# A change to a kernel

A Trainium2 kernel in Tile. Each change is traced through the code before it is run; then its result is given, and at the end why.

## The inputs

From the reference program:

~~~python
D_MODEL = 2048
BATCH = 1
SEQ = 256
DEPTH = 1
DEC_BATCH = 8
DEC_SEQ = 1
PAST_LEN = 2048
PAGE_SIZE = 128
H_A = 8
CH_A = D_MODEL // (2 * H_A)
W_A = H_A * CH_A
CHUNK = 128
H_B = 8
DK_B = D_MODEL // (2 * H_B)
DV_B = DK_B
W_B = H_B * DV_B
RET_CHUNK = 128
ROPE_THETA = 10000.0
IN_COLS = 2 * W_A + 4 * W_B
N_MEM = 256
H_X = 4
DH_X = D_MODEL // H_X
D_FF = 4 * D_MODEL
EPS = 1e-6
kernel_name = "hymba_gmlp_retnet_memxattn_step"
_first_inputs = setup_inputs
_narrow_inputs = setup_inputs
~~~

The reference program's inputs, by name, type and shape:

~~~text
x_prompt: float32 [1, 256, 2048]
x_sample: float32 [8, 1, 2048]
mem_prompt: float32 [1, 256, 2048]
cache_mem_k: float32 [1, 8, 256, 4, 512]
cache_mem_v: float32 [1, 8, 256, 4, 512]
state_ret: float32 [1, 8, 8, 128, 128]
norm1_g: float32 [1, 2048]
w_in: float32 [1, 2048, 6144]
sgu_norm_g: float32 [1, 1024]
sgu_w_s: float32 [1, 8, 128, 128]
sgu_b: float32 [1, 8, 128]
ret_gn_g: float32 [1, 1024]
w_out: float32 [1, 2048, 2048]
norm2_g: float32 [1, 2048]
mem_norm_g: float32 [1, 2048]
w_cq: float32 [1, 2048, 2048]
w_ck: float32 [1, 2048, 2048]
w_cv: float32 [1, 2048, 2048]
w_co: float32 [1, 2048, 2048]
norm3_g: float32 [1, 2048]
w_ff1: float32 [1, 2048, 8192]
w_ff2: float32 [1, 8192, 2048]
final_norm_g: float32 [2048]
~~~

## The kernel

This version passes the check below. Parts that the changes do not touch are left out, as marked.

~~~python
from collections import deque
import concourse.bass as bass
import concourse.tile as tile
from concourse import mybir
F32 = mybir.dt.float32
F32R = mybir.dt.float32r
AF = mybir.ActivationFunctionType
ALU = mybir.AluOpType
AX = mybir.AxisListType.X
T = 264
TOK = ((8, 128), (136, 128), (0, 8))
EPS = 1e-6
NSLOT = 26
N_RAW = 5
N_CAST = 4
PF = 6
NWARM = 4
FINE = 3
LEAD = 2
KV_AHEAD = 3
GELU_C = 0.7978845608028654
XSCALE = 512.0 ** -0.5
G_N1, G_SGU, G_GN, G_N2, G_MEM, G_N3, G_FIN = 0, 16, 24, 32, 48, 64, 80
GAMMA = [1.0 - 2.0 ** (-5 - h) for h in range(8)]
R4 = range(4)
def build(tc, I, O):
    cst = tc.tile_pool(name="cst", bufs=1)
    wpool = tc.tile_pool(name="wpool", bufs=1)
    spool = tc.tile_pool(name="spool", bufs=1)
    tpool = tc.tile_pool(name="tpool", bufs=1)
    psum = tc.tile_pool(name="psum", bufs=1, space=bass.MemoryType.PSUM)
    with cst as cst, wpool as wpool, spool as spool, tpool as tpool, psum as psum:
        with tc.manual_schedule():
            _emit(tc, cst, wpool, spool, tpool, psum, I, O)
def _emit(tc, cst, wpool, spool, tpool, psum, I, O):
    nc = tc.nc
    pe, act, dve, gp, sp = nc.tensor, nc.scalar, nc.vector, nc.gpsimd, nc.sync
    def slot(shape, name, dt=F32):
        return spool.tile(shape, dt, name=name, tag="s", bufs=NSLOT)
    def t264(name="t"):
        return tpool.tile([128, T], F32, name=name, tag="t", bufs=9)
    def t264r(name):
        return tpool.tile([128, T], F32R, name=name, tag="t", bufs=9)
    def small(n, name):
        return tpool.tile([128, n], F32, name=name, tag="sm", bufs=24)
    def half(name, dt=F32):
        return tpool.tile([128, 512], dt, name=name, tag="hf", bufs=3)
    def bank(shape, name):
        return psum.tile(shape, F32, name=name, tag="mm", bufs=5)
    def misc(shape, name):
        return psum.tile(shape, F32, name=name, tag="ms", bufs=3)
    S = {}
    def open_pool(key):
        S[key + "_cm"] = tc.tile_pool(name=key, bufs=1)
        S[key] = S[key + "_cm"].__enter__()
    def close_pool(key):
        S.pop(key)
        S.pop(key + "_cm").__exit__(None, None, None)
    cmat = cst.tile([128, 272], F32, name="cmat")
    ident, trilt = cmat[:, 0:128], cmat[:, 128:256]
    kdec = cmat[:, 256:272]
    gcol = cst.tile([128, 96], F32, name="gcol")
    ones = cst.tile([128, 256], F32, name="ones")
    neghalf = cst.tile([128, 4], F32, name="neghalf")
    sel = cst.tile([128, 8], F32R, name="sel")
    w00 = cst.tile([8, 8], F32, name="w00")
    halfgn = cst.tile([128, 8], F32, name="halfgn")
    def gain(base, k):
        return gcol[:, base + k:base + k + 1]
    def rsqrt(out, in_, n):
        gp.tensor_tensor(out=out, in0=in_, in1=neghalf[0:in_.shape[0], 0:n], op=ALU.pow)
    def transpose(out, in_):
        p = in_.shape[0]
        pe.transpose(out, in_, ident[0:p, 0:p])
    def split(hi, lo, src, scale=None):
        if scale is None:
            act.copy(hi, src)
            dve.tensor_tensor(out=lo, in0=src, in1=hi.bitcast(F32), op=ALU.subtract)
        else:
            act.activation(hi, src, AF.Copy, scale=scale)
            dve.scalar_tensor_tensor(out=lo, in0=src, scalar=scale, in1=hi.bitcast(F32),
                                     op0=ALU.mult, op1=ALU.subtract)
    chunks, started = [], []
    def group_last(w, opnd, evict):
        st = {}
        def mm(ci, hi, lo):
# ... lines 87 to 89 left out
            for m in R4:
                ps = bank([128, T], "acc")
                for i in range(8):
# ... lines 93 to 95 left out
                    b = l[:, i % 2, m * 128:(m + 1) * 128]
                    pe.matmul(ps[:], lhsT=a, rhs=xh, start=(i == 0), stop=False)
                    pe.matmul(ps[:], lhsT=a, rhs=xl, start=False, stop=False)
                    pe.matmul(ps[:], lhsT=b, rhs=xh, start=False, stop=(i == 7))
                if m == 3:
                    S["st4"].early()
# ... lines 102 to 104 left out
        for ci in R4:
            chunks.append(dict(src=w[ci], mm=mm, ci=ci, pre=None, post=None))
    def group_act(w, nk, opnd, evict, pre=None, rot=0, n=T):
        st = {}
        def mm(ci, hi, lo):
# ... lines 110 to 112 left out
            if len(started) < FINE:
                started.append(1)
                turns.sort(key=lambda t: t[1])
            for j, (m, k) in enumerate(turns):
                i = 2 * ci + k
                xh, xl = opnd((i + rot) % nk)
                a = hi[:, k, m * 128:(m + 1) * 128]
                b = lo[:, k, m * 128:(m + 1) * 128]
                ps = st["ps"][m][:]
                pe.matmul(ps, lhsT=a, rhs=xh, start=(i == 0), stop=False)
                pe.matmul(ps, lhsT=a, rhs=xl, start=False, stop=False)
                pe.matmul(ps, lhsT=b, rhs=xh, start=False, stop=(i == nk - 1))
                if j % 2:
                    yield
        for ci in range(nk // 2):
            chunks.append(dict(
                src=w[(ci + rot // 2) % (nk // 2)], mm=mm, ci=ci, pre=pre[ci] if pre and ci in pre else None,
                post=(lambda: evict(st["ps"])) if ci == nk // 2 - 1 else None))
    def group_mem(w, opnd, evict):
        st = {}
        def mm(ci, hi, lo):
            if ci == 0:
                st["ps"] = [bank([128, 512], "acc") for _ in range(2)]
            for tq in range(2):
                for k in range(2):
                    kt = 2 * ci + k
                    mh, ml = opnd(kt)
                    a = mh[:, tq * 128:(tq + 1) * 128]
                    b = ml[:, tq * 128:(tq + 1) * 128]
                    ps = st["ps"][tq][:]
                    pe.matmul(ps, lhsT=a, rhs=hi[:, k, :], start=(kt == 0), stop=False)
                    pe.matmul(ps, lhsT=a, rhs=lo[:, k, :], start=False, stop=False)
                    pe.matmul(ps, lhsT=b, rhs=hi[:, k, :], start=False, stop=(kt == 15))
                    yield
        for ci in range(8):
            chunks.append(dict(src=w[ci], mm=mm, ci=ci, pre=None,
                               post=(lambda: evict(st["ps"])) if ci == 7 else None))
    tasks, chains = [], []
    stores = deque()
    now = [0]
    def defer(gen, delay=1, front=False, lane=None):
        e = [now[0] + delay, gen, lane]
        if front:
            tasks.insert(0, e)
        else:
            tasks.append(e)
    def chain(gen, delay=1):
        chains.append([now[0] + delay, gen, None])
    def store(dst, src, delay=10):
        stores.append((now[0] + delay, dst, src))
    def advance(e):
        try:
            e[0] = now[0] + (next(e[1]) or 3)
            return True
        except StopIteration:
            return False
    def run_point():
        for e in list(chains):
            if e[0] <= now[0] and not advance(e):
                chains.remove(e)
        used = set()
        for e in tasks:
            if e[2] is not None:
                if e[2] in used:
                    continue
                used.add(e[2])
            if e[0] <= now[0]:
                if not advance(e):
                    tasks.remove(e)
                break
        while stores and stores[0][0] <= now[0]:
            _, dst, src = stores.popleft()
            sp.dma_start(out=dst, in_=src)
    def flush():
        while chains or tasks or stores:
            now[0] += 1
            run_point()
    class Stats:
        def __init__(self, n=T):
            self.n = n
            self.acc = tpool.tile([128, n], F32, name="sq", tag="sq", bufs=2)
            self.first, self.tail, self.ps = True, None, None
        def square(self, x):
            if self.first:
                act.activation(self.acc[:], x, AF.Square)
                self.first = False
                return None
            t = t264("sqt")
            act.activation(t[:, 0:self.n], x, AF.Square)
            return t
        def add(self, t):
            if t is not None:
                dve.tensor_tensor(out=self.acc[:], in0=self.acc[:], in1=t[:, 0:self.n], op=ALU.add)
        def early(self, tok=TOK):
            self.ps = [misc([128, 128], "msq") for _ in tok]
            for p, (c0, _) in zip(self.ps, tok):
                pe.matmul(p[:], lhsT=self.acc[:, c0:c0 + 128], rhs=ones[:, 0:128], start=True, stop=False)
        def column(self, tok=TOK):
            n = len(tok)
            v = small(3, "msv")
            if self.ps is not None:
                for i, (c0, _) in enumerate(tok):
                    pe.matmul(self.ps[i][:], lhsT=self.tail[:, c0:c0 + 128], rhs=ones[:, 0:128],
                              start=False, stop=True)
                    dve.tensor_scalar(out=v[:, i:i + 1], in0=self.ps[i][:, 0:1], scalar1=EPS, scalar2=None,
                                      op0=ALU.add)
            else:
                ps = misc([128, 3, 128], "msq")
                parts = [self.acc] + ([self.tail] if self.tail is not None else [])
                for i, (c0, _) in enumerate(tok):
                    for j, a in enumerate(parts):
                        pe.matmul(ps[:, i, :], lhsT=a[:, c0:c0 + 128], rhs=ones[:, 0:128],
                                  start=(j == 0), stop=(j == len(parts) - 1))
                dve.tensor_scalar(out=v[:, 0:n], in0=ps[:, 0:n, 0], scalar1=EPS, scalar2=None, op0=ALU.add)
            self.col = small(3, "msr")
            rsqrt(self.col[:, 0:n], v[:, 0:n], n)
        def spread(self, out, tok=TOK):
            ps = misc([128, self.n], "rsb")
            ds = []
            for i, (c0, n) in enumerate(tok):
                d = tpool.tile([128, 128], F32, name="dg", tag="ex", bufs=3)
                if i == 1:
                    act.activation(d[0:n, 0:n], ident[0:n, 0:n], AF.Copy, scale=self.col[0:n, i:i + 1])
                else:
                    dve.tensor_scalar(out=d[0:n, 0:n], in0=ident[0:n, 0:n], scalar1=self.col[0:n, i:i + 1],
                                      scalar2=None, op0=ALU.mult)
                ds.append(d)
            for d, (c0, n) in zip(ds, tok):
                pe.matmul(ps[:, c0:c0 + n], lhsT=ones[0:n, 128:256], rhs=d[0:n, 0:n], start=True, stop=True)
            if out is None:
                return ps
            act.copy(out, ps[:])
        def finish(self, key):
            self.column()
            yield 4
            r = tpool.tile([128, T], F32, name="rstd", tag="rstd", bufs=2)
            self.spread(r[:])
            S[key] = r
    def opnd_of(tiles):
        return lambda kt: (tiles[kt // 4][0][:, kt % 4, :], tiles[kt // 4][1][:, kt % 4, :])
    open_pool("rpool")
    dve.memset(ones[:, 0:128], 1.0 / 2048)
    dve.memset(ones[:, 128:256], 1.0)
    dve.memset(neghalf[:], -0.5)
    warm = small(1, "warm")
    act.copy(warm[:], ones[:, 0:1])
    hT = [slot([128, 4, T], f"hT{g}") for g in R4]
    def load_x(s, k0=0, k1=4):
        sp.dma_start(out=hT[s][:, k0:k1, :], in_=I["xT"][:, s, k0:k1, :])
    w0 = wpool.tile([128, 2, 512], F32, name="w", tag="w", bufs=N_RAW)
    def load_w0(k):
        sp.dma_start(out=w0[:, k, :], in_=chunks[0]["src"][:, k, :])
    def keep_warm(count):
        for _ in range(count):
            wm = bank([128, 256], "wm")
            pe.matmul(wm[:], lhsT=ones[:, 128:256], rhs=ones[:], start=True, stop=True)
    keep_warm(NWARM)
    A = [(slot([128, 4, T], "xh", F32R), slot([128, 4, T], "xl", F32R)) for _ in R4]
    st1 = Stats()
    def prep_x(s, ks=R4):
        for k in ks:
            split(A[s][0][:, k, :], A[s][1][:, k, :], hT[s][:, k, :], gain(G_N1, 4 * s + k))
    def square_x(s, ks=R4):
        for k in ks:
            x = hT[s][:, k, :]
            if s == 3 and k >= 2:
                t = t264("sqt")
                act.activation(t[:], x, AF.Square)
                if st1.tail is None:
                    st1.tail = t
                else:
                    dve.tensor_tensor(out=st1.tail[:], in0=st1.tail[:], in1=t[:], op=ALU.add)
            elif s == 0 and k == 0:
                gp.tensor_tensor(out=st1.acc[:], in0=x, in1=x, op=ALU.mult)
            else:
                t = t264("sqt")
                gp.tensor_tensor(out=t[:], in0=x, in1=x, op=ALU.mult)
                gp.tensor_tensor(out=st1.acc[:], in0=st1.acc[:], in1=t[:], op=ALU.add)
    def late_loads():
        sp.dma_start(out=cmat[:], in_=I["c_mat"])
        S["rope"] = slot([128, 2, T], "rope")
        sp.dma_start(out=S["rope"][:], in_=I["c_rope"].rearrange("p (a t) -> p a t", a=2))
    def clear():
        zt = half("zt")
        dve.memset(zt[:], 0.0)
        S["kq"] = [S["rpool"].tile([128, 256], F32R, name="kq", tag="kq", bufs=2) for _ in range(2)]
        yield
        for i in range(2):
            act.copy(S["kq"][i][:], zt[:, 0:256])
        dve.tensor_tensor(out=sel[:], in0=ident[:, 0:8], in1=ident[:, 32:40], op=ALU.add)
        act.activation(halfgn[:], gcol[:, G_GN:G_GN + 8], AF.Copy, scale=0.5)
    def sgu_loads():
        S["bbc"] = slot([128, 8, 128], "bbc")
        sp.dma_start(out=S["bbc"][:].rearrange("p h i -> p (h i)"),
                     in_=I["sgu_b"].rearrange("o h i -> (o h i)").partition_broadcast(128))
        S["gbc"] = slot([8, 1024], "gbc")
        sp.dma_start(out=S["gbc"][:], in_=I["sgu_norm_g"].rearrange("o f -> (o f)").partition_broadcast(8))
        sp.dma_start(out=w00[:], in_=I["w00"].partition_broadcast(8))
        S["wst"] = slot([128, 8, 128], "wst")
        sp.dma_start(out=S["wst"][:], in_=I["wsT"])
    def tables():
        r = tpool.tile([128, T], F32, name="rstd", tag="rstd", bufs=2)
        st1.spread(r[:])
        S["rs1"] = r
        tab = slot([128, 4, T], "tab")
        for a in range(2):
            dve.tensor_tensor(out=tab[:, a, :], in0=S["rope"][:, a, :], in1=r[:], op=ALU.mult)
        dve.tensor_scalar(out=tab[:, 2:4, :], in0=tab[:, 0:2, :], scalar1=128.0 ** -0.5, scalar2=None, op0=ALU.mult)
        S["tab"] = tab
    def normed(ps):
        z = [t264("z") for _ in R4]
        for m in R4:
            dve.tensor_tensor(out=z[m][:], in0=ps[m][:], in1=S["rs1"][:], op=ALU.mult)
        return z
    def gelu2(z, out):
# ... lines 328 to 331 left out
        for m in R4:
            dve.tensor_scalar(out=w[m][:], in0=w[m][:], scalar1=0.044715, scalar2=1.0, op0=ALU.mult, op1=ALU.add)
            gp.tensor_tensor(out=w[m][:], in0=w[m][:], in1=z[m][:], op=ALU.mult)
        yield 4
# ... lines 336 to 338 left out
        for m in R4:
            dve.scalar_tensor_tensor(out=out(m), in0=w[m][:], scalar=1.0, in1=z[m][:], op0=ALU.add, op1=ALU.mult)
        yield
    def ev_vA(g):
        def ev(ps):
            z = normed(ps)
            ge = slot([128, 4, T], "ge")
            if g == 0:
                sgu_loads()
                S["vn"] = [slot([128, 1024], "vn0"), slot([128, 1024], "vn1"), slot([8, 1024], "vns")]
                S["vsum"] = [small(2, "vsum") for _ in range(3)]
            def natural():
                for i, (c0, n) in enumerate(TOK):
                    tp = misc([n, 512], "tp")
                    for m in R4:
                        transpose(tp[:, m * 128:(m + 1) * 128], ge[:, m, c0:c0 + n])
                    act.activation(S["vn"][i][:, g * 512:(g + 1) * 512], tp[:], AF.Copy, scale=0.5,
                                   accum_out=S["vsum"][i][0:n, g:g + 1])
                    yield
            def gen():
                yield from gelu2(z, lambda m: ge[:, m, :])
                defer(natural(), 1)
                if g == 0:
                    chain(masks(), 12)
                else:
                    chain(layernorm(), 12)
                    for h in range(8):
                        defer(spatial(h), 56)
            chain(gen())
# ... lines 368 to 392 left out
    def masks():
        gp.tensor_tensor(out=S["wst"][:], in0=S["wst"][:], in1=trilt.unsqueeze(1).broadcast_to([128, 8, 128]),
                         op=ALU.mult)
        dg = cst.tile([8, 8, 8], F32, name="dg")
        gp.tensor_tensor(out=dg[:], in0=ident[0:8, 0:8].unsqueeze(1).broadcast_to([8, 8, 8]),
                         in1=w00[:].unsqueeze(2).broadcast_to([8, 8, 8]), op=ALU.mult)
        S["dg"] = dg
        yield
        S["spat"] = [slot([128, 4, T], "spat") for _ in range(2)]
# ... lines 402 to 417 left out
    mix = {}
    def split4(dst, src):
        for m in R4:
            act.copy(dst[0][:, m, :], src[m][:])
        yield
        for m in R4:
            dve.tensor_tensor(out=dst[1][:, m, :], in0=src[m][:], in1=dst[0][:, m, :].bitcast(F32), op=ALU.subtract)
    def pair(name):
        return slot([128, 4, T], name + "h", F32R), slot([128, 4, T], name + "l", F32R)
    def ev_u(g):
        def ev(ps):
            z = normed(ps)
            mix[g] = pair("mu")
            def gen():
                yield from gelu2(z, lambda m: z[m][:])
                for m in R4:
                    dve.scalar_tensor_tensor(out=z[m][:], in0=z[m][:], scalar=0.5, in1=S["spat"][g][:, m, :],
                                             op0=ALU.mult, op1=ALU.mult)
                yield
                yield from split4(mix[g], z)
            chain(gen())
        return ev
    def ev_rope(which, g):
        def ev(ps):
            o = slot([128, 4, T], which)
            S.setdefault(which, []).append(o)
            tab = S["tab"]
            ta = 0 if which == "q" else 2
            z = [t264("z") for _ in R4]
            a = [t264("ra") for _ in R4]
            for m in R4:
                act.copy(z[m][:], ps[m][:])
                dve.tensor_tensor(out=a[m][:], in0=ps[m][:], in1=tab[:, ta, :], op=ALU.mult)
            def gen():
                for m in R4:
                    for lo, hi in ((0, 64), (64, 0)):
                        gp.tensor_tensor(out=o[lo:lo + 64, m, :], in0=z[m][hi:hi + 64, :],
                                         in1=tab[hi:hi + 64, ta + 1, :], op=ALU.mult)
                yield 10
                for m in R4:
                    dve.tensor_tensor(out=o[:, m, :], in0=o[:, m, :], in1=a[m][:], op=ALU.add)
            chain(gen())
            if which == "q" and g == 0:
                chain(clear(), 12)
        return ev
    def ev_v(g):
        def ev(ps):
            vt = slot([128, 4, T], "vt")
            S.setdefault("v", []).append(vt)
            for m in R4:
                dve.tensor_tensor(out=vt[:, m, :], in0=ps[m][:], in1=S["rs1"][:], op=ALU.mult)
            if g == 0:
                S["state"] = {}
                load_state(0)
                load_state(1)
            for h in range(4 * g, 4 * g + 4):
                defer(retention(h), 3 + 16 * (h % 2), lane=f"r{h % 2}")
        return ev
    def load_state(h):
        if h < 8:
            t = slot([128, 8, 128], "state")
            sp.dma_start(out=t[:], in_=I["stateT"][h])
            d = tpool.tile([128, 256], F32, name="dec", tag="ex", bufs=3)
            sp.dma_start(out=d[:], in_=I["c_dec"][h])
            S["state"][h] = (t, d)
    def retention(h):
        g, m = h // 4, h % 4
        qt, kt, vt = S["q"][g][:, m, :], S["k"][g][:, m, :], S["v"][g][:, m, :]
        st, dec = S["state"].pop(h)
        def row(name):
            return S["rpool"].tile([128, 384], F32, name=name, tag="st", bufs=4)
        kn, vn = row("kn"), row("vn")
        sm = S["rpool"].tile([128, 384], F32, name="sm", tag="sm", bufs=2)
        kq = S["kq"][h % 2]
        tp = misc([128, 512], "tp")
        for i in range(2):
            c0 = TOK[i][0]
            transpose(tp[:, i * 128:(i + 1) * 128], kt[:, c0:c0 + 128])
        for i, src in enumerate((kt, qt)):
            transpose(tp[0:8, 256 + i * 128:384 + i * 128], src[:, 0:8])
        for i in range(2):
            act.activation(kn[:, i * 128:(i + 1) * 128], tp[:, i * 128:(i + 1) * 128], AF.Copy,
                           scale=kdec[:, i * 8 + h:i * 8 + h + 1])
        act.copy(kq[0:8, :], tp[0:8, 256:512])
        dve.tensor_tensor(out=kq[32:40, :], in0=tp[0:8, 256:512], in1=kq[0:8, :].bitcast(F32), op=ALU.subtract)
        yield
        tp = misc([128, 256], "tp")
        for i in range(2):
            c0 = TOK[i][0]
            transpose(tp[:, i * 128:(i + 1) * 128], vt[:, c0:c0 + 128])
        act.copy(vn[:, 0:256], tp[:])
        yield
        sc = misc([128, 384], "sc")
        pe.matmul(sc[:, 0:256], lhsT=kt[:, 8:136], rhs=qt[:, 8:T], start=True, stop=True)
        pe.matmul(sc[:, 256:384], lhsT=kt[:, 136:T], rhs=qt[:, 136:T], start=True, stop=True)
        dve.tensor_tensor(out=sm[:, 0:256], in0=sc[:, 0:256], in1=dec[:], op=ALU.mult)
        dve.tensor_tensor(out=sm[:, 256:384], in0=sc[:, 256:384], in1=dec[:, 0:128], op=ALU.mult)
        load_state(h + 2)
        yield
        pp = misc([128, 128], "pp")
        for i in range(2):
            c = slice(i * 128, (i + 1) * 128)
            pe.matmul(pp[:], lhsT=kn[:, c], rhs=vn[:, c], start=(i == 0), stop=(i == 1))
        so = S["rpool"].tile([128, 128], F32, name="so", tag="so", bufs=2)
        act.copy(so[:], pp[:])
        store(O["state_p"][h], so[:])
        act.activation(st[:], st[:], AF.Copy, scale=GAMMA[h])
        yield
        rs_t = S["rpool"].tile([128, 8], F32, name="rs_t", tag="rs_t", bufs=2)
        for b0 in range(0, 8, 2):
            bc = misc([128, 2, 256], "bc")
            for j in range(2):
                b = b0 + j
                pe.matmul(bc[:, j, :], lhsT=sel[:, b:b + 1].broadcast_to([128, 128]), rhs=kq[:], start=True, stop=True)
            for j in range(2):
                b = b0 + j
                dve.scalar_tensor_tensor(out=st[:, b, :], in0=bc[:, j, 0:128], scalar=vt[:, b:b + 1],
                                         in1=st[:, b, :], op0=ALU.mult, op1=ALU.add)
                j2 = S["rpool"].tile([128, 128], F32, name="rjk", tag="rjk", bufs=1)
                dve.scalar_tensor_tensor(out=j2[:], in0=st[:, b, :], scalar=1.0, in1=bc[:, j, 128:256],
                                         op0=ALU.mult, op1=ALU.mult, accum_out=rs_t[:, b:b + 1])
            yield 2
        store(O["state_s"][h], st[:])
        yield 2
        rp = misc([128, 3, 128], "rp")
        pe.matmul(rp[:, 0, :], lhsT=sm[:, 0:128], rhs=vn[:, 0:128], start=True, stop=True)
        pe.matmul(rp[:, 1, :], lhsT=sm[:, 128:256], rhs=vn[:, 0:128], start=True, stop=False)
        pe.matmul(rp[:, 1, :], lhsT=sm[:, 256:384], rhs=vn[:, 128:256], start=False, stop=True)
        transpose(rp[0:8, 2, :], rs_t[:])
        rn, jk = kn, sm
        s1, s2 = small(3, "gs1"), small(3, "gs2")
        dve.memset(s1[:], 0.0)
        dve.memset(s2[:], 0.0)
        for i, (c0, n) in enumerate(TOK):
            act.activation(rn[0:n, i * 128:(i + 1) * 128], rp[0:n, i, :], AF.Copy, accum_out=s1[0:n, i:i + 1])
        def norm():
            nm = small(3, "gnm")
            dve.tensor_scalar(out=nm[:], in0=s1[:], scalar1=-1.0 / 128, scalar2=None, op0=ALU.mult)
            yield 2
            for i, (c0, n) in enumerate(TOK):
                act.activation(jk[0:n, i * 128:(i + 1) * 128], rn[0:n, i * 128:(i + 1) * 128], AF.Square,
                               bias=nm[0:n, i:i + 1], accum_out=s2[0:n, i:i + 1])
            yield
            va, rs = small(3, "gva"), small(3, "grs")
            dve.tensor_scalar(out=va[:], in0=s2[:], scalar1=1.0 / 128, scalar2=EPS, op0=ALU.mult, op1=ALU.add)
            rsqrt(rs[:], va[:], 3)
            yield 2
            for i, (c0, n) in enumerate(TOK):
                y = rn[0:n, i * 128:(i + 1) * 128]
                dve.tensor_scalar(out=y, in0=y, scalar1=nm[0:n, i:i + 1], scalar2=rs[0:n, i:i + 1],
                                  op0=ALU.add, op1=ALU.mult)
        chain(norm(), 2)
        yield 16
        tp = misc([128, T], "tp")
        for i, (c0, n) in enumerate(TOK):
            transpose(tp[:, c0:c0 + n], rn[0:n, i * 128:(i + 1) * 128])
        act.activation(vt, tp[:], AF.Copy, scale=halfgn[:, h:h + 1])
    def ev_g(g):
        def ev(ps):
            z = normed(ps)
            mix[2 + g] = pair("mg")
            def gen():
                w = [t264("gw") for _ in R4]
                for m in R4:
                    act.activation(w[m][:], z[m][:], AF.Tanh, scale=0.5)
                yield
                for m in R4:
                    dve.scalar_tensor_tensor(out=w[m][:], in0=w[m][:], scalar=1.0, in1=z[m][:],
                                             op0=ALU.add, op1=ALU.mult)
                    dve.tensor_tensor(out=w[m][:], in0=w[m][:], in1=S["v"][g][:, m, :], op=ALU.mult)
                yield
                yield from split4(mix[2 + g], w)
            chain(gen())
        return ev
    def ev_res(g, dst, st, gbase, name):
        def ev(ps):
            if g == 0:
                S[st] = Stats()
            dst.append(pair(name))
            oh, ol = dst[-1]
            h = [hT[g][:, m, :] for m in R4]
            for m in R4:
                dve.tensor_tensor(out=h[m], in0=h[m], in1=ps[m][:], op=ALU.add)
            def gen():
                for m in R4:
                    act.activation(oh[:, m, :], h[m], AF.Copy, scale=gain(gbase, g * 4 + m))
                yield 2
                for m in R4:
                    dve.scalar_tensor_tensor(out=ol[:, m, :], in0=h[m], scalar=gain(gbase, g * 4 + m),
                                             in1=oh[:, m, :].bitcast(F32), op0=ALU.mult, op1=ALU.subtract)
                t = [S[st].square(h[m]) for m in R4]
                yield
                for m in R4:
                    S[st].add(t[m])
                if g == 3:
                    defer(S[st].finish(st + "r"), 8, front=True)
            chain(gen())
        return ev
    memop = []
    def mem_load(s):
        t = slot([128, 4, 256], "memn")
        sp.dma_start(out=t[:], in_=I["memT"][:, s])
        return t
    def mem_prep():
        st = Stats(256)
        nxt = mem_load(0)
        yield 6
        for s in R4:
# ... lines 626 to 628 left out
            mh, ml = slot([128, 4, 256], "memh", F32R), slot([128, 4, 256], "meml", F32R)
            memop.append((mh, ml))
            for k in R4:
                split(mh[:, k, :], ml[:, k, :], t[:, k, :], gain(G_MEM, 4 * s + k))
                q = st.square(t[:, k, :])
                yield 2
                st.add(q)
        def fin():
            tok = ((0, 128), (128, 128))
            st.column(tok)
            yield 4
            S["rsmb"] = cst.tile([128, 256], F32, name="rsmb")
            st.spread(S["rsmb"][:], tok)
            S["rsm"] = st.col
        defer(fin(), 10, front=True)
    qx, q8, oT, oS = [], [], {}, {}
    kvq = deque()
    kv_list = [(w, h, b) for h in R4 for w in ("kN", "vT") for b in range(8)]
    kv_next = [0]
    def kv_fill():
        while kv_next[0] < len(kv_list) and len(kvq) < KV_AHEAD:
            w, h, b = kv_list[kv_next[0]]
            t = S["mpool"].tile([128, 1024], F32, name="kv", tag="kv", bufs=KV_AHEAD)
            sp.dma_start(out=t[:], in_=I[w][h, b])
            kvq.append(t)
            kv_next[0] += 1
    def ev_cq(h):
        def ev(ps):
            if h == 0:
                zt = half("zt")
                dve.memset(zt[:], 0.0)
                S["qs"] = S["mpool"].tile([128, 512], F32R, name="qs", tag="qs", bufs=1)
                S["pst"] = S["mpool"].tile([128, 256], F32R, name="pst", tag="pst", bufs=1)
                act.copy(S["qs"][:], zt[:])
                act.copy(S["pst"][:], zt[:, 0:256])
                kv_fill()
            z = [t264("z") for _ in R4]
            for m in R4:
                dve.tensor_tensor(out=z[m][:], in0=ps[m][:], in1=S["st2r"][:], op=ALU.mult)
            qh, ql = pair("q")
            qx.append((qh, ql))
            small8 = S["mpool"].tile([128, 4, 8], F32, name="q8", tag="q8", bufs=4)
            q8.append(small8)
            def gen():
                for m in R4:
                    act.copy(small8[:, m, :], z[m][:, 0:8])
                    act.copy(qh[:, m, :], z[m][:])
                yield 4
                for m in R4:
                    gp.tensor_tensor(out=ql[:, m, :], in0=z[m][:], in1=qh[:, m, :].bitcast(F32), op=ALU.subtract)
            chain(gen())
            defer(sample_attn(h), 4, lane="kv")
        return ev
    def join_o(h):
        if h in oT and h in oS:
            oh, ol = oT[h]
            split(oh[:, :, 0:8], ol[:, :, 0:8], oS[h][:])
    def softmax(s, n, then=None):
        mx, nb, sm, rc = small(1, "mx"), small(1, "nb"), small(1, "sm"), small(1, "rc")
        dve.tensor_reduce(out=mx[0:n, :], in_=s, op=ALU.max, axis=AX)
        dve.tensor_scalar(out=nb[0:n, :], in0=mx[0:n, :], scalar1=-XSCALE, scalar2=None, op0=ALU.mult)
        ex = tpool.tile([128, 256], F32, name="ex", tag="ex", bufs=3)
        act.activation(ex[0:n, :], s, AF.Exp, scale=XSCALE, bias=nb[0:n, :], accum_out=sm[0:n, :])
        def gen():
            dve.reciprocal(rc[0:n, :], sm[0:n, :])
            dve.tensor_scalar(out=ex[0:n, :], in0=ex[0:n, :], scalar1=rc[0:n, :], scalar2=None, op0=ALU.mult)
            if then is not None:
                yield 2
                yield from then(ex)
        chain(gen(), 2)
        return ex
    def sample_attn(h):
        qs, pst = S["qs"], S["pst"]
        tp = misc([8, 512], "tp")
        for m in R4:
            transpose(tp[:, m * 128:(m + 1) * 128], q8[h][:, m, :])
        act.copy(qs[0:8, :], tp[:])
        dve.tensor_tensor(out=qs[32:40, :], in0=tp[:], in1=qs[0:8, :].bitcast(F32), op=ALU.subtract)
        sc = small(16, "scs")
        yield
        for b in range(8):
            kv_fill()
            kc = kvq.popleft()
            qb = misc([128, 512], "qb")
            pe.matmul(qb[:], lhsT=sel[:, b:b + 1].broadcast_to([128, 128]), rhs=qs[:], start=True, stop=True)
            for i in range(2):
                jk = half("kjk")
                dve.scalar_tensor_tensor(out=jk[:], in0=kc[:, i * 512:(i + 1) * 512], scalar=1.0, in1=qb[:],
                                         op0=ALU.mult, op1=ALU.mult, accum_out=sc[:, i * 8 + b:i * 8 + b + 1])
            yield 5
            kv_fill()
        tp = misc([8, 256], "tp")
        for i in range(2):
            transpose(tp[:, i * 128:(i + 1) * 128], sc[:, i * 8:(i + 1) * 8])
        def spread_p(p):
            act.copy(pst[0:8, :], p[0:8, :])
            yield 2
            dve.tensor_tensor(out=pst[32:40, :], in0=p[0:8, :], in1=pst[0:8, :].bitcast(F32), op=ALU.subtract)
        softmax(tp[:], 8, spread_p)
        yield 11
        so = S["mpool"].tile([128, 4, 8], F32, name="so", tag="so", bufs=4)
        for b in range(8):
            kv_fill()
            vc = kvq.popleft()
            pb = misc([128, 256], "pb")
            pe.matmul(pb[:], lhsT=sel[:, b:b + 1].broadcast_to([128, 128]), rhs=pst[:], start=True, stop=True)
            for d in R4:
                jk = half("vjk")
                dve.scalar_tensor_tensor(out=jk[:, 0:256], in0=vc[:, d * 256:(d + 1) * 256], scalar=1.0, in1=pb[:],
                                         op0=ALU.mult, op1=ALU.mult, accum_out=so[:, d, b:b + 1])
            yield 4
            kv_fill()
        oS[h] = so
        join_o(h)
    def ev_mk(h):
        def ev(ps):
            z = [t264("kz") for _ in R4]
            for m in R4:
                dve.tensor_tensor(out=z[m][:, 0:256], in0=ps[m][:], in1=S["rsmb"][:], op=ALU.mult)
                store(O["mem_k"][h, :, m], z[m][:, 0:256])
            kh, kl = slot([128, 4, 256], "kh", F32R), slot([128, 4, 256], "kl", F32R)
            S["mk"] = (kh, kl)
            def gen():
                for m in R4:
                    act.copy(kh[:, m, :], z[m][:, 0:256])
                yield 4
                for m in R4:
                    gp.tensor_tensor(out=kl[:, m, :], in0=z[m][:, 0:256], in1=kh[:, m, :].bitcast(F32),
                                     op=ALU.subtract)
            chain(gen())
        return ev
    def ev_mv(h):
        def ev(ps):
            v = slot([128, 2, 512], "vnat")
            for tq in range(2):
                act.activation(v[:, tq, :], ps[tq][:], AF.Copy, scale=S["rsm"][:, tq:tq + 1])
            store(O["mem_v"][h], v[:])
            vh, vl = slot([128, 2, 512], "vh", F32R), slot([128, 2, 512], "vl", F32R)
            defer(prompt_attn(h, S["mk"], vh, vl), 2, front=True)
            def gen():
                act.copy(vh[:], v[:])
                yield
                gp.tensor_tensor(out=vl[:], in0=v[:], in1=vh[:].bitcast(F32), op=ALU.subtract)
            chain(gen(), 2)
        return ev
    def prompt_attn(h, mk, vh, vl):
# ... lines 775 to 777 left out
        for tq in range(2):
            sc = misc([128, 256], "sc")
            c = slice(8 + tq * 128, 136 + tq * 128)
            for k in R4:
                pe.matmul(sc[:], lhsT=qh[:, k, c], rhs=kh[:, k, :], start=(k == 0), stop=False)
                pe.matmul(sc[:], lhsT=qh[:, k, c], rhs=kl[:, k, :], start=False, stop=False)
                pe.matmul(sc[:], lhsT=ql[:, k, c], rhs=kh[:, k, :], start=False, stop=(k == 3))
            ps.append(softmax(sc[:], 128))
            yield 6 if tq else 2
        tp = misc([128, 2, 256], "tp")
        for mt in range(2):
            for tq in range(2):
# ... lines 790 to 811 left out
        def ev(ps):
            rh, rl = pair("r")
            ffb.setdefault(b, []).append((rh, rl))
            r = [t264("r") for _ in R4]
            for m in R4:
                dve.scalar_tensor_tensor(out=r[m][:], in0=ps[m][:], scalar=0.0, in1=S["st3r"][:],
                                         op0=ALU.max, op1=ALU.mult)
            def gen():
                for m in R4:
                    act.activation(rh[:, m, :], r[m][:], AF.Square)
                    act.activation(r[m][:], r[m][:], AF.Square)
                yield 4
                for m in R4:
                    dve.tensor_tensor(out=rl[:, m, :], in0=r[m][:], in1=rh[:, m, :].bitcast(F32), op=ALU.subtract)
            chain(gen())
        return ev
    def ev_ff2(b, g):
        def ev(ps):
            h = [hT[g][:, m, :] for m in R4]
            for m in R4:
                dve.tensor_tensor(out=h[m], in0=h[m], in1=ps[m][:], op=ALU.add)
            if b < 7:
                return
            if g == 0:
                S["st4"] = Stats()
                ghs = slot([128, 4, T], "gh")
                S["gh"] = [ghs[:, q, :] for q in R4]
            def gen():
                t = [S["st4"].square(h[m]) for m in R4]
                gh = S["gh"][g]
                act.activation(gh, h[3], AF.Copy, scale=gain(G_FIN, 4 * g + 3))
                yield
                for m in R4:
                    S["st4"].add(t[m])
            chain(gen())
        return ev
    def ev_last(m, ps):
        h = hT[3][:, m, :]
        dve.tensor_tensor(out=h, in0=h, in1=ps[:], op=ALU.add)
        if m < 3:
            S["st4"].add(S["st4"].square(h))
        else:
            t = t264("sqt")
            act.activation(t[:], h, AF.Square)
            S["st4"].tail = t
            act.activation(S["gh"][3], h, AF.Copy, scale=gain(G_FIN, 15))
# ... lines 858 to 881 left out
    def ff2(b):
        for g in R4:
            src, opnd = I["w_ff2"][g, 4 * b:4 * b + 4], lambda kt: opnd_of(ffb[b])(kt)
            if b == 7 and g == 3:
                group_last(src, opnd, ev_last)
            else:
                group_act(src, 8, opnd, ev_ff2(b, g))
# ... lines 889 to 895 left out
    def emit_dma(i):
        t = wpool.tile([128, 2, 512], F32, name="w", tag="w", bufs=N_RAW)
        sp.dma_start(out=t[:], in_=chunks[i]["src"])
        raws[i] = t
    def emit_hi(i):
        hi = wpool.tile([128, 2, 512], F32R, name="wh", tag="wh", bufs=N_CAST)
        for k in (slice(0, 1), slice(1, 2)) if i < FINE else (slice(0, 2),):
            act.copy(hi[:, k, :], raws[i][:, k, :])
        his[i] = hi
    def emit_lo(i):
        lo = wpool.tile([128, 2, 512], F32R, name="wl", tag="wl", bufs=N_CAST)
        hi = his.pop(i)
        raw = raws.pop(i)
        for k in (slice(0, 1), slice(1, 2)) if i < FINE else (slice(0, 2),):
            dve.tensor_tensor(out=lo[:, k, :], in0=raw[:, k, :], in1=hi[:, k, :].bitcast(F32), op=ALU.subtract)
        casts[i] = (hi, lo)
    load_w0(0)
    load_x(0, 0, 1)
    sp.dma_start(out=gcol[:], in_=I["gains"])
# ... lines 915 to 924 left out
    wh0 = wpool.tile([128, 2, 512], F32R, name="wh", tag="wh", bufs=N_CAST)
    wl0 = wpool.tile([128, 2, 512], F32R, name="wl", tag="wl", bufs=N_CAST)
# ... lines 927 to 970 left out
        for j, _ in enumerate(ck["mm"](ck["ci"], hi, lo)):
# ... lines 972 to 978 left out
    st = S["st4"]
# ... lines 980 to 982 left out
    r = tpool.tile([128, T], F32, name="rstd", tag="rstd", bufs=2)
# ... lines 984 to 994 left out
_OUTS = [("yT", (128, 4, 4, T)), ("mem_k", (4, 128, 4, 256)), ("mem_v", (4, 128, 2, 512)),
# ... lines 996 to 1013 left out
def _layout(x):
    import numpy as np
    c = np.ascontiguousarray
    def weight(w):
        k, n = w.shape[-2:]
        return c(w.reshape(k // 256, 2, 128, n // 512, 512).transpose(3, 0, 2, 1, 4))
    def cols(a):
        d = a.shape[-1]
        return a.reshape(-1, d).T.reshape(4, 4, 128, -1).transpose(2, 0, 1, 3)
# ... lines 1023 to 1035 left out
def _results(r):
    import numpy as np
    c = np.ascontiguousarray
    y = r["yT"].transpose(3, 1, 2, 0).reshape(T, 2048)
    mem_k = r["mem_k"].transpose(3, 0, 2, 1).reshape(1, 1, 256, 4, 512)
    mem_v = r["mem_v"].transpose(2, 1, 0, 3).reshape(1, 1, 256, 4, 512)
    return (c(y[8:].reshape(1, 256, 2048)), c(y[:8].reshape(8, 1, 2048)), c(mem_k), c(mem_v),
            c(r["state_p"].reshape(1, 1, 8, 128, 128)),
            c(r["state_s"].transpose(2, 0, 3, 1).reshape(1, 8, 8, 128, 128)),
            c(r["chunk_v"].reshape(1, 8, 1, 8, 128)))
def kernel(**inputs):
# ... lines 1047 to 1050 left out
    arrays, I, O = {}, {}, {}
    data = _layout({k: _np.asarray(v) for k, v in inputs.items()})
    data.update({k: _np.ascontiguousarray(v) for k, v in _constants().items()})
    for name, a in data.items():
        arrays[f"in_{name}_dram"] = a
        I[name] = nc.dram_tensor(f"in_{name}_dram", a.shape, mybir.dt.from_np(a.dtype), kind="ExternalInput").ap()
    for name, shape in _OUTS:
        O[name] = nc.dram_tensor(f"out_{name}_dram", shape, F32, kind="ExternalOutput").ap()
# ... lines 1059 to 1063 left out
~~~

## The check

Each version is built for the chip and then run in the instruction-level simulator with its race detector on. The run must end, and the outputs must be finite and agree with the reference within bounds. A version can fail by a data race, a semaphore race, a deadlock, NaN or inf, wrong values, a read of memory that it has not written, or a refusal by the build. The simulator fills memory that was never written with NaN and refuses most reads of bytes that still belong to an earlier tile. Tile gives a tile its slot at its first write; tiles of one tag take their slots in the order in which the code first writes them, while other ready work may be reordered; a deadlock over slots is found when the kernel is built.

## Change 1, to the kernel above

~~~diff
--- before.py
+++ after.py
@@ -29,10 +29,11 @@
     spool = tc.tile_pool(name="spool", bufs=1)
     tpool = tc.tile_pool(name="tpool", bufs=1)
     psum = tc.tile_pool(name="psum", bufs=1, space=bass.MemoryType.PSUM)
-    with cst as cst, wpool as wpool, spool as spool, tpool as tpool, psum as psum:
+    dpool = tc.tile_pool(name="dpool", bufs=1, space=bass.MemoryType.DRAM)
+    with cst as cst, wpool as wpool, spool as spool, tpool as tpool, psum as psum, dpool as dpool:
         with tc.manual_schedule():
-            _emit(tc, cst, wpool, spool, tpool, psum, I, O)
-def _emit(tc, cst, wpool, spool, tpool, psum, I, O):
+            _emit(tc, cst, wpool, spool, tpool, psum, dpool, I, O)
+def _emit(tc, cst, wpool, spool, tpool, psum, dpool, I, O):
     nc = tc.nc
     pe, act, dve, gp, sp = nc.tensor, nc.scalar, nc.vector, nc.gpsimd, nc.sync
     def slot(shape, name, dt=F32):
@@ -62,7 +63,6 @@
     gcol = cst.tile([128, 96], F32, name="gcol")
     ones = cst.tile([128, 256], F32, name="ones")
     neghalf = cst.tile([128, 4], F32, name="neghalf")
-    sel = cst.tile([128, 8], F32R, name="sel")
     w00 = cst.tile([8, 8], F32, name="w00")
     halfgn = cst.tile([128, 8], F32, name="halfgn")
     def gain(base, k):
@@ -293,13 +293,7 @@
         S["rope"] = slot([128, 2, T], "rope")
         sp.dma_start(out=S["rope"][:], in_=I["c_rope"].rearrange("p (a t) -> p a t", a=2))
     def clear():
-        zt = half("zt")
-        dve.memset(zt[:], 0.0)
-        S["kq"] = [S["rpool"].tile([128, 256], F32R, name="kq", tag="kq", bufs=2) for _ in range(2)]
-        yield
-        for i in range(2):
-            act.copy(S["kq"][i][:], zt[:, 0:256])
-        dve.tensor_tensor(out=sel[:], in0=ident[:, 0:8], in1=ident[:, 32:40], op=ALU.add)
+        yield
         act.activation(halfgn[:], gcol[:, G_GN:G_GN + 8], AF.Copy, scale=0.5)
     def sgu_loads():
         S["bbc"] = slot([128, 8, 128], "bbc")
@@ -467,9 +461,10 @@
             for m in R4:
                 dve.tensor_tensor(out=vt[:, m, :], in0=ps[m][:], in1=S["rs1"][:], op=ALU.mult)
             if g == 0:
-                S["state"] = {}
+                S["state"], S["kqd"] = {}, {}
                 load_state(0)
                 load_state(1)
+            defer(sample_rows(g), 2)
             for h in range(4 * g, 4 * g + 4):
                 defer(retention(h), 3 + 16 * (h % 2), lane=f"r{h % 2}")
         return ev
@@ -480,6 +475,25 @@
             d = tpool.tile([128, 256], F32, name="dec", tag="ex", bufs=3)
             sp.dma_start(out=d[:], in_=I["c_dec"][h])
             S["state"][h] = (t, d)
+    def sample_rows(g):
+        cols = S["rpool"].tile([128, 2, 32], F32, name="kqcol", tag="kqcol", bufs=1)
+        for i, w in enumerate("kq"):
+            act.copy(cols[:, i, :].rearrange("p (m b) -> p m b", m=4), S[w][g][:, :, 0:8])
+        yield 2
+        tp = misc([32, 2, 128], "tp")
+        for i in range(2):
+            transpose(tp[:, i, :], cols[:, i, :])
+        rows = S["rpool"].tile([32, 256], F32, name="kqrow", tag="kqrow", bufs=1)
+        act.copy(rows[:], tp[:].rearrange("p a d -> p (a d)"))
+        S["kqd"][g] = dpool.tile([32, 256], F32, name=f"kqd{g}")
+        store(S["kqd"][g][:], rows[:], 3)
+        yield
+    def rows_of(h, b0):
+        t = S["rpool"].tile([128, 2, 256], F32, name="bkq", tag="bkq", bufs=4)
+        r = 8 * (h % 4) + b0
+        sp.dma_start(out=t[:].rearrange("p b f -> p (b f)"),
+                     in_=S["kqd"][h // 4][r:r + 2, :].rearrange("b f -> (b f)").partition_broadcast(128))
+        return t
     def retention(h):
         g, m = h // 4, h % 4
         qt, kt, vt = S["q"][g][:, m, :], S["k"][g][:, m, :], S["v"][g][:, m, :]
@@ -488,18 +502,13 @@
             return S["rpool"].tile([128, 384], F32, name=name, tag="st", bufs=4)
         kn, vn = row("kn"), row("vn")
         sm = S["rpool"].tile([128, 384], F32, name="sm", tag="sm", bufs=2)
-        kq = S["kq"][h % 2]
-        tp = misc([128, 512], "tp")
+        tp = misc([128, 256], "tp")
         for i in range(2):
             c0 = TOK[i][0]
             transpose(tp[:, i * 128:(i + 1) * 128], kt[:, c0:c0 + 128])
-        for i, src in enumerate((kt, qt)):
-            transpose(tp[0:8, 256 + i * 128:384 + i * 128], src[:, 0:8])
         for i in range(2):
             act.activation(kn[:, i * 128:(i + 1) * 128], tp[:, i * 128:(i + 1) * 128], AF.Copy,
                            scale=kdec[:, i * 8 + h:i * 8 + h + 1])
-        act.copy(kq[0:8, :], tp[0:8, 256:512])
-        dve.tensor_tensor(out=kq[32:40, :], in0=tp[0:8, 256:512], in1=kq[0:8, :].bitcast(F32), op=ALU.subtract)
         yield
         tp = misc([128, 256], "tp")
         for i in range(2):
@@ -522,21 +531,20 @@
         act.copy(so[:], pp[:])
         store(O["state_p"][h], so[:])
         act.activation(st[:], st[:], AF.Copy, scale=GAMMA[h])
-        yield
+        ahead = rows_of(h, 0)
+        yield 6
         rs_t = S["rpool"].tile([128, 8], F32, name="rs_t", tag="rs_t", bufs=2)
         for b0 in range(0, 8, 2):
-            bc = misc([128, 2, 256], "bc")
-            for j in range(2):
-                b = b0 + j
-                pe.matmul(bc[:, j, :], lhsT=sel[:, b:b + 1].broadcast_to([128, 128]), rhs=kq[:], start=True, stop=True)
+            bc = ahead
+            if b0 < 6:
+                ahead = rows_of(h, b0 + 2)
             for j in range(2):
                 b = b0 + j
                 dve.scalar_tensor_tensor(out=st[:, b, :], in0=bc[:, j, 0:128], scalar=vt[:, b:b + 1],
                                          in1=st[:, b, :], op0=ALU.mult, op1=ALU.add)
-                j2 = S["rpool"].tile([128, 128], F32, name="rjk", tag="rjk", bufs=1)
-                dve.scalar_tensor_tensor(out=j2[:], in0=st[:, b, :], scalar=1.0, in1=bc[:, j, 128:256],
+                dve.scalar_tensor_tensor(out=bc[:, j, 0:128], in0=st[:, b, :], scalar=1.0, in1=bc[:, j, 128:256],
                                          op0=ALU.mult, op1=ALU.mult, accum_out=rs_t[:, b:b + 1])
-            yield 2
+            yield 4
         store(O["state_s"][h], st[:])
         yield 2
         rp = misc([128, 3, 128], "rp")
@@ -655,12 +663,6 @@
     def ev_cq(h):
         def ev(ps):
             if h == 0:
-                zt = half("zt")
-                dve.memset(zt[:], 0.0)
-                S["qs"] = S["mpool"].tile([128, 512], F32R, name="qs", tag="qs", bufs=1)
-                S["pst"] = S["mpool"].tile([128, 256], F32R, name="pst", tag="pst", bufs=1)
-                act.copy(S["qs"][:], zt[:])
-                act.copy(S["pst"][:], zt[:, 0:256])
                 kv_fill()
             z = [t264("z") for _ in R4]
             for m in R4:
@@ -697,20 +699,29 @@
                 yield from then(ex)
         chain(gen(), 2)
         return ex
+    def spread_row(src):
+        t = S["mpool"].tile([128, 512], F32, name="brow", tag="brow", bufs=3)
+        n = src.shape[-1]
+        sp.dma_start(out=t[:, 0:n], in_=src.partition_broadcast(128))
+        return t
     def sample_attn(h):
-        qs, pst = S["qs"], S["pst"]
-        tp = misc([8, 512], "tp")
-        for m in R4:
-            transpose(tp[:, m * 128:(m + 1) * 128], q8[h][:, m, :])
-        act.copy(qs[0:8, :], tp[:])
-        dve.tensor_tensor(out=qs[32:40, :], in0=tp[:], in1=qs[0:8, :].bitcast(F32), op=ALU.subtract)
+        tp = misc([32, 128], "tp")
+        transpose(tp[:], q8[h][:].rearrange("p m b -> p (m b)"))
+        q32 = half("q32")[0:32, 0:128]
+        act.copy(q32, tp[:])
+        qd = dpool.tile([8, 4, 128], F32, name=f"qd{h}")
+        pd = dpool.tile([8, 256], F32, name=f"pd{h}")
+        store(qd[:].rearrange("b m d -> m b d"), q32, 3)
         sc = small(16, "scs")
-        yield
+        yield 8
+        rows = deque(spread_row(qd[b].rearrange("m d -> (m d)")) for b in range(2))
+        yield 4
         for b in range(8):
             kv_fill()
             kc = kvq.popleft()
-            qb = misc([128, 512], "qb")
-            pe.matmul(qb[:], lhsT=sel[:, b:b + 1].broadcast_to([128, 128]), rhs=qs[:], start=True, stop=True)
+            if b < 6:
+                rows.append(spread_row(qd[b + 2].rearrange("m d -> (m d)")))
+            qb = rows.popleft()
             for i in range(2):
                 jk = half("kjk")
                 dve.scalar_tensor_tensor(out=jk[:], in0=kc[:, i * 512:(i + 1) * 512], scalar=1.0, in1=qb[:],
@@ -721,21 +732,24 @@
         for i in range(2):
             transpose(tp[:, i * 128:(i + 1) * 128], sc[:, i * 8:(i + 1) * 8])
         def spread_p(p):
-            act.copy(pst[0:8, :], p[0:8, :])
-            yield 2
-            dve.tensor_tensor(out=pst[32:40, :], in0=p[0:8, :], in1=pst[0:8, :].bitcast(F32), op=ALU.subtract)
+            store(pd[:], p[0:8, :], 2)
+            return
+            yield
         softmax(tp[:], 8, spread_p)
         yield 11
+        rows = deque(spread_row(pd[b]) for b in range(2))
+        yield 4
         so = S["mpool"].tile([128, 4, 8], F32, name="so", tag="so", bufs=4)
         for b in range(8):
             kv_fill()
             vc = kvq.popleft()
-            pb = misc([128, 256], "pb")
-            pe.matmul(pb[:], lhsT=sel[:, b:b + 1].broadcast_to([128, 128]), rhs=pst[:], start=True, stop=True)
+            if b < 6:
+                rows.append(spread_row(pd[b + 2]))
+            pb = rows.popleft()
             for d in R4:
                 jk = half("vjk")
-                dve.scalar_tensor_tensor(out=jk[:, 0:256], in0=vc[:, d * 256:(d + 1) * 256], scalar=1.0, in1=pb[:],
-                                         op0=ALU.mult, op1=ALU.mult, accum_out=so[:, d, b:b + 1])
+                dve.scalar_tensor_tensor(out=jk[:, 0:256], in0=vc[:, d * 256:(d + 1) * 256], scalar=1.0,
+                                         in1=pb[:, 0:256], op0=ALU.mult, op1=ALU.mult, accum_out=so[:, d, b:b + 1])
             yield 4
             kv_fill()
         oS[h] = so
~~~

### Trace

1. The diff, hunk by hunk.
- `build`/`_emit`: new DRAM pool `dpool`.
- Constants: `sel` removed.
- `clear()`: removes `zt`, `kq` and the `sel` write; keeps `halfgn`.
- `ev_v`: adds `S["kqd"]` and `defer(sample_rows(g), 2)`.
- `sample_rows`, `rows_of`: rpool tags `kqcol`, `kqrow` (1 buf each) and `bkq` (4 bufs), and DRAM tiles `kqd0`, `kqd1`.
- `retention`: no `kq` or PSUM `bc`; rows come through `rows_of`; the junk output goes into `bc[:, j, 0:128]`; yields become 6 and 4.
- `ev_cq`: removes `qs` and `pst`.
- `spread_row`: mpool tag `brow`, 3 bufs.
- `sample_attn`: DRAM tiles `qd{h}` and `pd{h}`, the `q32` half tile, and row broadcasts instead of `sel` matmuls.

2. Who writes the rows that `rows_of` reads? `cols[:, i, m*8+b]` takes `S[w][g][:, m, b]`, with i=0 for k and i=1 for q. The transpose gives `tp[m*8+b, i, d]`, and `rows` is [32, 256] with k in 0:128 and q in 128:256. For h=0, b0=0, r is 0; for h=5, b0=4, r = 8*1+4 = 12; for h=7, b0=6, r is 30 and the slice is 30:32. The last row is in bounds. `bc[:, j, 0:128]` is k and `bc[:, j, 128:256]` is q, the layout the old `kq` had. The fp32 value is carried whole, so nothing of the hi/lo split is lost.

3. Is the transpose legal? `in_` is [128, 32], `ident` is [128, 128], and the output is [32, 2, 128] fp32, 1 KiB in one bank. The two transposes fill separate columns and do not accumulate. ScalarE evacuates the bank, and DMA never touches PSUM. This closes.

4. Could the `kqd` load be emitted before its store? With `ev_v(0)` at point 0, `sample_rows` runs at 2 and 4, and the store is due at 7. `retention(0)` runs at 3, 6, 9 and 12 at the earliest, and calls `rows_of` in that fourth step. `tasks` holds `sample_rows(0)` ahead of `retention(0)`, so contention delays the retention at least as much. `stores` is a FIFO tested only at its head, so an earlier entry of delay 10 could hold the store back. At g=0 no printed retention store exists yet; `layernorm` and `spatial` are left out. At g=1, `retention(4)` waits in lane `r0` behind heads 0 and 2, each needing more than 40 points, which leaves the queue time to drain if `ev_v(1)` comes one group after `ev_v(0)`.

5. `bkq` slots. At a loop trip a lane holds `bc` and the new `ahead`, two tiles. Two lanes hold four, and the tag has four. At b0=6 no further tile is taken. Each older `bc` has its last DVE read emitted before the next `rows_of` in that lane, so each reuse waits on earlier code. No slot cycle follows.

6. The in-place junk output. The first DVE instruction reads `bc[:, j, 0:128]`. The second writes that range and reads `st` and `bc[:, j, 128:256]`. Input and output ranges are disjoint, and k for this j is already consumed. The Trainium skill's VectorE page says the pipeline drain does not make a same-engine read-after-write safe; the `st[:, b, :]` dependence was there before, and Tile's semaphores cover tracked accesses, the new write-after-read included. It closes.

7. `sample_attn`, first half. `q8[h]` is [128, 4, 8], viewed as [128, 32]; the transpose gives row m*8+b. The store is `qd[:].rearrange("b m d -> m b d")`, shape [4, 8, 128], from `q32`, shape [32, 128]. Element order agrees: row m*8+b meets (m, b). The ranks differ. If DMA operands must match in shape, the build refuses; if element counts decide, 4*8*128 = 4096 = 32*128 passes. The Trainium skill does not say, and no printed line settles it. The SBUF side steps partitions in dim 0 only, so addressing is sound.

8. Order of the `qd` store and load. A start at T makes the store due at T+3 and the loads at T+8. A blocking head would have to be due at T+8 or later, so appended between T-2 and T. The printed sources there are `mem_k` and `mem_v`, delay 10. At h=0 with a clear queue the store leaves at T+3. The group order is left out, so the later heads cannot be placed exactly.

9. Order of the `pd` store and load. With `softmax` at U, the chain runs at U+2, `then` at U+4, the store is due at U+6, and the loads come at U+11. A `mem_k` or `mem_v` store appended from U+1 to U+4 would hold the head until U+11 or later; tasks run before stores within a point, so the load would precede the write. The first half takes 12+8*5 = 52 points, so U = T+52, and the window is four points wide. With groups of 32 points in the order cq, mk, mv, head 0 has U=56 and `mem_v` at 64, outside the window. Head 1 could come near it, depending on collisions with `prompt_attn` and on the driver loop, both left out. This is a possible fault, not a shown one.

10. `brow` slots. Two rows are ahead, a third is appended, then one is popped: three tiles, three slots. At b=6 and 7 nothing is appended. Row b+2 reaches 7 at b=5. The slots of the `qd` rows have their reads emitted before the `pd` rows take them. `q32` holds one of three `hf` slots until its store, and the first `kjk` comes at T+12. A delay-10 head appended by T clears by T+10. This closes.

11. `spread_p` has `return` before `yield`, so it stays a generator and stores on its first step. `p[0:8, :]` is already normalized by `rc`. `pd[b]` gives 256 values, and `pb[:, 0:256]` reads only what was loaded, so the unwritten half of a `brow` tile is not read.

12. Space, bytes per partition. Printed cst tiles: 1088+384+1024+32+32+32+256+1024 = 3872. wpool: 13*4096 = 53248. spool: 26*4224 = 109824. tpool: 9504+1536+6144+2112+3072+2112 = 24480. rpool: 6144+3072+1024+64+8192+256+1024 = 19776. Total: 211200 against about 208 KiB, so about 1,600 remain. mpool: 12288+512+512+6144 = 19456, slightly less than rpool. It fits if the left-out lines add no sizeable tag.

13. Removed names. `sel`, `S["kq"]`, `qs` and `pst` have no remaining printed reader. The zero fill served rows that the `sel` matmul read; those matmuls are gone.

14. Weighing. Layout, slot counts and space close on printed lines. The riskiest new access is the `pd` load at U+11, closed in the ordinary case by `store(pd[:], p[0:8, :], 2)` being due at U+6; head blocking could break it. Next is the rank mismatch of the `qd` store. Neither is established as a fault, so the forecast is a pass with real doubt.

Verdict before the run: it passes the check (chance of passing: 60 in 100).

### Result

The version produced NaN or inf.

~~~text
NonfiniteError: pd1_6892 has 32768 nan elements, 100%
~~~

## Trying a fix

Step 9 found this fault for head 1. `pd1` names that DRAM tile; 32768 is 128 * 256, one broadcast `pd[b]`. Its load was issued before its queued store. The scratch store must bypass `stores`; steps 4 and 8 show the same slip for `kqd` and `qd`.

~~~diff
--- before.py
+++ after.py
@@ -487,5 +487,5 @@
         act.copy(rows[:], tp[:].rearrange("p a d -> p (a d)"))
         S["kqd"][g] = dpool.tile([32, 256], F32, name=f"kqd{g}")
-        store(S["kqd"][g][:], rows[:], 3)
+        sp.dma_start(out=S["kqd"][g][:], in_=rows[:])
         yield
     def rows_of(h, b0):
@@ -712,5 +712,5 @@
         qd = dpool.tile([8, 4, 128], F32, name=f"qd{h}")
         pd = dpool.tile([8, 256], F32, name=f"pd{h}")
-        store(qd[:].rearrange("b m d -> m b d"), q32, 3)
+        sp.dma_start(out=qd[:].rearrange("b m d -> m b d"), in_=q32)
         sc = small(16, "scs")
         yield 8
@@ -733,5 +733,5 @@
             transpose(tp[:, i * 128:(i + 1) * 128], sc[:, i * 8:(i + 1) * 8])
         def spread_p(p):
-            store(pd[:], p[0:8, :], 2)
+            sp.dma_start(out=pd[:], in_=p[0:8, :])
             return
             yield
~~~

The `pd` write is now emitted at U+4, since chains run at every point, before its loads at U+11 at the earliest. The `qd` and `kqd` writes also precede their loads in code order. No tile or byte is added, and `q32` and `ex` end their use sooner. SP may wait for producers, but those are emitted earlier, so no cycle is evident. A value fault hidden behind the NaN remains the main risk. Chance of passing: 86 in 100.

The patched version passed the check.

The run confirms that the failing load came from store order and that the three direct writes cure it; the patched version was not run on a chip. "Step 9 found this fault for head 1" overstates: step 9 said "could come near it". Steps 4 and 8 did not show the same slip for `kqd` and `qd` either; they left it open. The `qd` and `kqd` hunks are not proven alone. Given up is the delay that kept SP from waiting on these producers. The remaining printed `store` calls write only outputs.

## Why change 1 failed

A due time in `stores` emits nothing: `while stores and stores[0][0] <= now[0]` tests only the head, so a `mem_k` or `mem_v` entry, likely the blocker, can outlast the fixed `yield 11`. Tile's dependences follow emission order, so a read emitted first does not wait for a later write. Before the change, `spread_p` wrote `pst` from the chain itself, with no queue between. The driver loop is left out, so the printed lines do not fix which entry stood at the head. The code and the message together settle that a chip would be harmed: it would load old DRAM contents as probabilities.

The trace in hindsight. Step 9 described the very mechanism, then left it as "a possible fault, not a shown one". It placed head 0 by assuming "groups of 32 points in the order cq, mk, mv" and gave head 1 only "could come near it". Step 14 called the load "closed in the ordinary case" by a due time. The head-only test, the default `delay=10` and the fixed `yield 11` already showed that no line tied reader to writer, across four heads with four `mem_k` stores and one `mem_v` store each. That should have outweighed the calm of the pass forecast.

Step 7's rank doubt was moot: the failing version was built and ran as far as `pd1`, and the patched version passed with the same shapes. The space sum in step 12 and the `brow` count in step 10 recount correctly.

To carry over. When a change sends data through a tile whose write is deferred in a queue, check that the code makes the write be emitted before the read. A due time earlier than a fixed yield is not enough if the queue tests only its head and an entry ahead can be due later.
